# A change to a kernel

A Trainium2 kernel in raw Bass. Each change is traced through the code before it is run; then its result is given, and at the end why.

## The inputs

From the reference program:

~~~python
D_MODEL = 1024
BATCH = 1
SEQ = 256
DEPTH = 2
DEC_BATCH = 1
DEC_SEQ = 256
PAST_LEN = 128
GRID_W = 64
Q_BLOCK = 128
ROPE_THETA = 10000.0
EPS = 1e-6
N_HEADS_A = 8
N_KV_HEADS_A = 2
HEAD_DIM_A = 64
N_HEADS_B = 8
QK_NOPE_DIM = 64
QK_ROPE_DIM = 32
V_DIM_B = 64
Q_LORA = 256
KV_LORA = 128
WIDTH_A = N_HEADS_A * HEAD_DIM_A
WIDTH_B = N_HEADS_B * V_DIM_B
D_MIX = WIDTH_A + WIDTH_B
KV_WIDTH_A = N_KV_HEADS_A * HEAD_DIM_A
D_IN = WIDTH_A + 2 * KV_WIDTH_A + Q_LORA + KV_LORA + QK_ROPE_DIM
D_FF = 2816
CONV_W = 3
N_MOD = 6
kernel_name = "hybrid_gqa_mla_convffn_encoder"
_drawn_inputs = setup_inputs
def setup_inputs(seed: int = 0) -> dict:
    key = jax.random.key(seed)
    ks = jax.random.split(key, 24)
    f32 = jnp.float32
    def nrm(k, shape, scale):
        return jax.random.normal(k, shape, f32) * scale
    def gain(k, shape):
        return 1.0 + 0.02 * jax.random.normal(k, shape, f32)
    return {
        "x_prompt": nrm(ks[0], (BATCH, SEQ, D_MODEL), 1.0),
        "x_sample": nrm(ks[1], (DEC_BATCH, DEC_SEQ, D_MODEL), 1.0),
        "c_prompt": nrm(ks[2], (BATCH, D_MODEL), 1.0),
        "c_sample": nrm(ks[3], (DEC_BATCH, D_MODEL), 1.0),
        "w_ada": nrm(ks[4], (DEPTH, D_MODEL, N_MOD * D_MODEL), 0.02),
        "b_ada": nrm(ks[5], (DEPTH, N_MOD * D_MODEL), 0.01),
        "g_attn": gain(ks[6], (DEPTH, D_MODEL)),
        "w_in": nrm(ks[7], (DEPTH, D_MODEL, D_IN), D_MODEL ** -0.5),
        "g_q_a": gain(ks[8], (DEPTH, HEAD_DIM_A)),
        "g_k_a": gain(ks[9], (DEPTH, HEAD_DIM_A)),
        "g_cq": gain(ks[10], (DEPTH, Q_LORA)),
        "w_uq": nrm(ks[11], (DEPTH, Q_LORA, N_HEADS_B * (QK_NOPE_DIM + QK_ROPE_DIM)), Q_LORA ** -0.5),
        "g_ckv": gain(ks[12], (DEPTH, KV_LORA)),
        "w_ukv": nrm(ks[13], (DEPTH, KV_LORA, N_HEADS_B * (QK_NOPE_DIM + V_DIM_B)), KV_LORA ** -0.5),
        "g_out_a": gain(ks[14], (DEPTH, WIDTH_A)),
        "g_out_b": gain(ks[15], (DEPTH, WIDTH_B)),
        "w_o": nrm(ks[16], (DEPTH, D_MIX, D_MODEL), D_MIX ** -0.5),
        "g_ffn": gain(ks[17], (DEPTH, D_MODEL)),
        "w_up": nrm(ks[18], (DEPTH, D_MODEL, 2 * D_FF), D_MODEL ** -0.5),
        "conv_w": nrm(ks[19], (DEPTH, CONV_W, 2 * D_FF), CONV_W ** -0.5),
        "conv_b": nrm(ks[20], (DEPTH, 2 * D_FF), 0.01),
        "w_down": nrm(ks[21], (DEPTH, D_FF, D_MODEL), D_FF ** -0.5),
        "g_final": gain(ks[22], (D_MODEL,)),
    }
def setup_inputs(seed=0):
    import zlib
    import numpy as np
    out = dict(_drawn_inputs(seed))
    spreads = {}
    factors = {'g_attn': 8.0,
     'g_q_a': 8.0,
     'g_k_a': 8.0,
     'g_cq': 8.0,
     'g_ckv': 6.842,
     'g_out_a': 7.082,
     'g_out_b': 7.209,
     'g_ffn': 5.532,
     'conv_b': 8.0,
     'g_final': 2.821}
    for name, (base, spread) in spreads.items():
        noise = np.random.default_rng([zlib.crc32(name.encode()), seed]).standard_normal(out[name].shape)
        drawn = base * np.exp(spread * noise) if base else spread * noise
        out[name] = __import__('jax').numpy.asarray(drawn.astype(out[name].dtype))
    for name, factor in factors.items():
        out[name] = (out[name] * factor).astype(out[name].dtype)
    return out
~~~

## The kernel

This version passes the check below. Parts that the changes do not touch are left out, as marked.

~~~python
from contextlib import ExitStack
import concourse.bass as bass
import numpy as np
from concourse import mybir
F32 = mybir.dt.float32
F32R = mybir.dt.float32r
ALU = mybir.AluOpType
ACT = mybir.ActivationFunctionType
AX_X = mybir.AxisListType.X
P = 128
D_MODEL = 1024
DEPTH = 2
SEQ = 256
NSEQ = 2
T = NSEQ * SEQ
TT = T // P
KD = D_MODEL // P
# ... lines 18 to 30 left out
N_MOD = 6
# ... lines 32 to 38 left out
CHUNKS = [(C_Q, HEADS * HD, 2), (C_CQ, Q_LORA + KV_LORA + ROT, 2), (C_K, 2 * KV_HEADS * HD, 4)]
S_CHUNK = [0, KD // 2, KD]
LAT_BANK = (2, 3, 2)
SLOT = 1024
RING = 4
GROUPS = [8, 8, 6]
S_IN = 0
S_UQ = S_IN + 10
S_UKV = S_UQ + 2
S_WO = S_UKV + 1
S_FFN = S_WO + KD
# ... lines 50 to 55 left out
SLOTS = _at
assert sum(GROUPS) == FT
# ... lines 58 to 63 left out
PC_CW = PC_BADA + N_MOD * KD
PC_CB = PC_CW + 3 * 2 * FT
NPC = PC_CB + 2 * FT
SHIFT_A, SCALE_A, GATE_A, SHIFT_F, SCALE_F, GATE_F = range(N_MOD)
PAIRS = [("a", s, (p, p + 4)) for s in range(NSEQ) for p in range(4)]
PAIRS += [("b", s, (h, h + 1)) for s in range(NSEQ) for h in range(0, HEADS, 2)]
NP = len(PAIRS)
NA = NP // 2
def pair_tile(j):
    group, _, heads = PAIRS[j]
    return heads[0] if group == "a" else KD // 2 + heads[0] // 2
N_EVENTS = 3 * KD // 2
# ... lines 76 to 102 stand in the diff
ADA_TAKES = {key: n for key, _, n in ADA_PLAN}
ADA_SLOT_AT = [0] * KD + [at for _, at, n in ADA_PLAN for _ in range(n)]
N_ADA = KD * len(ORDER)
assert len(ADA_SLOT_AT) == N_ADA, len(ADA_SLOT_AT)
AHEAD = 2 * RING
def behind(k):
    at = ADA_SLOT_AT[k - ADA_RING]
    if k < KD + ADA_RING:
        return RING + k - KD
    attention = at - at % SLOTS + S_WO - 1
    return min(at + AHEAD, attention + RING + 1) if at <= attention else at + AHEAD
ADA_BEHIND = [behind(k) for k in range(KD, N_ADA)]
ADA_BEHIND = [max(ADA_BEHIND[:k + 1]) for k in range(len(ADA_BEHIND))]
assert ADA_BEHIND[-1] < DEPTH * SLOTS
def plan_banks(L, count):
    use = {}
    def take(key, bank):
        use[key] = (bank, count[bank])
# ... lines 121 to 154 left out
def encoder_kernel(nc, x_t, x_rows, c_t, c_rows, w_slots, shift_slots, ada_slots, params, g_qk, g_fin, tables, q_table, ident_d, y_t):
    ctx = ExitStack()
    with ctx:
        base = [16512]
        def sem(name):
            return ctx.enter_context(nc.semaphore(name))
# ... lines 161 to 176 left out
        ada_raw = put("ada_raw", [P, 4, SLOT])
        c_all = put("c_all", [P, NSEQ, SLOT])
        ada_prod = put("ada_prod", [P, SLOT])
# ... lines 180 to 187 left out
        cact = put("cact", [P, KD, NSEQ])
# ... lines 189 to 192 left out
        ident = put("ident", [P, P])
# ... lines 194 to 203 left out
        rinv = put("rinv", [P, NP, 4])
        va = put("va", [P, TT, KV_HEADS, HD])
        tq = put("tq", [P, SEQ])
        scale1 = put("scale1", [P, KD])
        part = put("part", [P, 2, KD, NSEQ])
        unread = put("unread", [P, 6 * DEPTH + 1])
        assert base[0] <= nc.sbuf_usable_end, base[0]
# ... lines 211 to 221 left out
        prob = put("prob", [P, 2, 4, SEQ], at=at_att)
# ... lines 223 to 229 left out
        shift0 = put("shift0", [P, KD, SLOT], at=at_act)
# ... lines 231 to 233 left out
        x_tok = put("x_tok", [P, TT, D_MODEL], at=at_proj)
        c_row = put("c_row", [P, D_MODEL], at=at_h)[0:NSEQ, :]
# ... lines 236 to 241 stand in the diff
        ps = ctx.enter_context(nc.psum_tensor("ps", [P, 8, 512], F32))
        def qk_stat(r, h0, nh):
# ... lines 244 to 274 left out
        hi_done = sem("hi_done")
        split_done = sem("split_done")
# ... lines 277 to 282 stand in the diff
        full = [sem(f"bank_full{b}") for b in range(8)]
        free = [sem(f"bank_free{b}") for b in range(8)]
# ... lines 285 to 306 left out
        qt_ready = sem("qt_ready")
# ... lines 308 to 311 left out
        s_full = sem("s_full")
        pt_full = sem("pt_full")
# ... lines 314 to 322 stand in the diff
        group_root = sem("group_root")
        on_ready = sem("on_ready")
# ... lines 325 to 340 left out
        def wait_full(eng, L, key, plus=0):
            eng.wait_ge(full[bank(key)], n_use(L, key) + 1 + plus)
        def wait_free(eng, L, key, plus=0):
# ... lines 344 to 356 left out
        block = ctx.enter_context(nc.Block())
        N_LOADS = 1
# ... lines 359 to 366 stand in the diff
                sp.dma_start(w_raw[:, j, :], w_slots[n]).then_inc(raw_landed[j], 16)
            def load_shift(k):
                sp.dma_start(shift0[:, k, :], shift_slots[k]).then_inc(shift0_landed[k], 16)
            def load_x(q):
                sp.dma_start(x[:, 2 * q:2 * q + 2, :], x_t[:, 2 * q:2 * q + 2, :]).then_inc(x_landed[q], 16)
            def load_rows(t):
                sp.dma_start(x_tok[:, t, :], x_rows[:, t, :]).then_inc(rows_landed[t], 16)
            sp.dma_start(cact[:], c_t).then_inc(c_landed, 16)
            sp.dma_start(c_row, c_rows).then_inc(c_landed, 16)
            sp.dma_start(ident[:], ident_d).then_inc(ident_landed, 16)
            load_ada(0, 0)
            sp.dma_start(par[:, 0, 0:PC_FIRST], params[:, 0, 0:PC_FIRST]).then_inc(par_first_landed, 16)
# ... lines 379 to 403 left out
            sp.dma_start(gqk[:], g_qk).then_inc(tables_landed, 16)
            sp.dma_start(tab[:], tables).then_inc(tables_landed, 16)
            sp.dma_start(tq[:], q_table).then_inc(q_table_landed, 16)
            load_x(3)
            load_shift(7)
            sp.dma_start(par[:, 0, PC_FIRST:], params[:, 0, PC_FIRST:]).then_inc(par_landed, 16)
            sp.dma_start(par[:, 1, :], params[:, 1, :]).then_inc(par_landed, 16)
            sp.dma_start(gfin[:], g_fin).then_inc(loaded, 16)
# ... lines 412 to 417 left out
            for s, k0, k1 in stores:
                c = slice(s * SEQ, (s + 1) * SEQ)
                sp.wait_ge(y_done, KD * s + k1)
                sp.dma_start(y_t[:, k0:k1, c], x[:, k0:k1, c]).then_inc(stored, 16)
            sp.wait_ge(stored, 16 * len(stores))
        @block.gpsimd
        def _(pool):
# ... lines 425 to 450 left out
            def head_tables(L):
                if L == 0:
                    pool.wait_ge(tables_landed, 32)
                    nc.gpsimd.tensor_scalar(gqk[:, :, 0, :], gqk[:, :, 0, :], HD ** -0.5, None, ALU.mult)
# ... lines 455 to 457 left out
                for w in range(2):
                    g = gqk[:, L, w:w + 1, :]
                    nc.gpsimd.tensor_tensor(cg(L)[:, w], cos_a, g.broadcast_to([P, 2, HD]), ALU.mult)
                    for f in range(2):
                        nc.gpsimd.tensor_tensor(quarter(sg_t(L)[:, w], f), quarter(sin_a, f),
                                                quarter(g, 1 - f).broadcast_to([P, 2, 2, HD // 4]), ALU.mult)
                nc.gpsimd.drain()
                pool.sem_inc(tables_ready, 1)
            for L in range(DEPTH):
                if L == 0:
                    for n in range(RING):
                        lo_slot(n, n)
                    head_tables(0)
# ... lines 471 to 483 stand in the diff
                    total = (ssum if group == "a" else ssq_b)[:, c]
                    pool.wait_ge(o_done, NP * L + j + 1)
                    if k % 4 == 0:
                        nc.gpsimd.tensor_tensor(total, o_t[:, k, c], o_t[:, k, c], ALU.mult)
                    else:
                        nc.gpsimd.tensor_tensor(o_sq[:, 0, :], o_t[:, k, c], o_t[:, k, c], ALU.mult)
                        nc.gpsimd.drain()
                        nc.gpsimd.tensor_tensor(total, total, o_sq[:, 0, :], ALU.add)
# ... lines 492 to 499 stand in the diff
                        n = L * SLOTS + S_WO + 1 + (i - 2) // 4
                        lo_quarter(n % RING, n, (i - 2) % 4)
                lo_slots(L * SLOTS + S_WO + 4, L * SLOTS + SLOTS)
        @block.tensor
        def _(pe):
            mm = nc.tensor.matmul
            pe.sem_inc(slot_free, RING - 1)
            def slot(L, s):
                pe.wait_ge(split_done, L * SLOTS + s + 1)
                return (L * SLOTS + s) % RING
            def product(out, stat, mov, first, last, release=0):
                hh = mm(out, stat[0], mov[0], start=first, stop=False)
                hl = mm(out, stat[0], mov[1], start=False, stop=False)
# ... lines 513 to 516 left out
                return mm(out, stat[1], mov[0], start=False, stop=last)
            def norm_sums(n, s):
                pe.wait_ge(ssum_ready, 2 * (n - 1) + s + 1)
                for t in range(2):
                    last = mm(ps[:, 6 + s, SEQ + t:SEQ + t + 1], ssum[:, (2 * s + t) * P:(2 * s + t + 1) * P], ones[:, 0:1],
# ... lines 522 to 620 left out
            for L in range(DEPTH):
                if L == 0:
# ... lines 623 to 627 left out
                    pe.wait_ge(c_rows_ready, NSEQ)
                def part(c, j, k, t, out, first, last, release=0):
                    _, width, n = CHUNKS[c]
# ... lines 631 to 700 left out
                for n in range(HEADS):
# ... lines 702 to 704 left out
                    for k in range(2):
                        at = (n % 4 * 2 + k) * P
                        last = product(ps[:, bank(key), :], [r[:, j, at:at + P] for r in (w_hi, w_lo)],
                                       [r[:, k, :] for r in (ct_hi, ct_lo)], k == 0, k == 1,
                                       {0: 2, 4: 1}.get(n, 0) * int(k == 0))
# ... lines 710 to 722 left out
                def expand_keys(p):
                    j = (L * SLOTS + S_UKV) % RING
# ... lines 725 to 727 left out
                            [r[:, j, p * P:p * P + P] for r in (w_hi, w_lo)], [latent(r, 2) for r in range(2)],
                            True, True).then_inc(full[bank(key)], 1)
# ... lines 730 to 735 stand in the diff
                    for q in range(2):
                        last = nc.tensor.transpose(ps[:, QT_BANK, q * P:q * P + P],
                                                   proj[:, 2 * s + q, C_Q + heads[0] * P:C_Q + heads[0] * P + P], ident[:])
                    last.then_inc(qt_full, 1)
                def scores(j):
                    group, s, heads = PAIRS[j]
                    c = slice(s * SEQ, (s + 1) * SEQ)
                    if group == "a":
                        pe.wait_ge(qt_ready, NA * L + j + 1)
                    if j == 0:
                        pe.wait_ge(ka_ready, L + 1)
                        for b, key in enumerate((("kv", 0), "krt")):
                            pe.wait_ge(free[b], n_use(L, key) + 1)
                    elif j == 1:
                        pe.wait_ge(ct_ready, 3 * L + 3)
                    else:
                        pe.wait_ge(exp_ready, 4 * (NP * L + j - 1))
                    if j == NA:
                        pe.wait_ge(krt_ready, L + 1)
                    for q in range(2):
                        if group == "a":
                            parts = [(q_t[:, j % 2, q * P:q * P + P], ka_t[:, c])]
                        else:
                            p, at = heads[0] // 2, s * SEQ + q * P
                            parts = [(qn[:, p, at:at + P], kn[:, p, c]), (qr[:, p, at:at + P], kr_t[:, c])]
                        for n, (st, mv) in enumerate(parts):
                            for u in range(2):
                                r = slice(64 * u, 64 * u + 64)
                                last = mm(ps[:, S_BANK[j % 2] + u, q * SEQ:(q + 1) * SEQ], st[r], mv[r], start=n == 0,
                                          stop=n == len(parts) - 1)
                    last.then_inc(s_full, 1)
                def prob_transposes(j):
                    if j == 0:
# ... lines 769 to 780 stand in the diff
                                if j == 0 and u + q + k == 0:
                                    last.then_inc(slot_free, 1)
                    last.then_inc(pt_full, 1)
                def outputs(j):
                    group, s, heads = PAIRS[j]
                    if j == 0:
# ... lines 787 to 792 stand in the diff
                            v = va[:, 2 * s + k, u, :] if group == "a" else vb[:, 2 * s + k, heads[u], :]
                            last = mm(ps[64 * u:64 * u + 64, O_BANK, 0:SEQ], v, prob_t[:, j % 2, u, k, :],
                                      start=(k == 0), stop=(k == 1))
                    last.then_inc(o_full, 1)
                def group_sums(n):
                    pe.wait_ge(o_summed, (NP - 1) * L + (NA, NA + 4, NP - 1)[n])
                    if n == 0:
                        pe.wait_ge(qt_ready, NA * (L + 1))
                        total = ssum[:]
                    else:
                        pe.wait_ge(on_ready, N_EVENTS * L + KD // 2)
                        total = ssq_b[:, (n - 1) * SEQ:n * SEQ]
                    last = mm(sum_view(n), ones[:], total, start=True, stop=n < 2)
                    if n == 2:
# ... lines 807 to 820 stand in the diff
                        expand_keys(0)
                    if i == 1:
                        expand_keys(1)
                        expand_keys(2)
                    if i == 2:
# ... lines 826 to 839 stand in the diff
                group_sums(2)
                for m in range(2, TAIL):
# ... lines 842 to 845 left out
                for g, n in enumerate(GROUPS):
                    peeled = 0
                    if g == 0:
                        peeled = 1
                        def up_part(s, i, half, k, release):
                            c = slice(s * SEQ, (s + 1) * SEQ)
                            key = ("up", 0, i, half)
                            j = (L * SLOTS + S_UP[0] + 2 * i + half) % RING
# ... lines 854 to 876 left out
                    with pe.Fori(peeled, n // 2) as it:
                        for e in range(2):
                            for half in range(2):
                                key = ("up", g, e, half)
                                pe.wait_ge(split_done, 4 * it + (L * SLOTS + S_UP[g] + 2 * e + half + 1))
# ... lines 882 to 898 left out
        def _(act):
# ... lines 900 to 909 left out
            def make_h(n, s, k0, k1):
# ... lines 911 to 913 left out
                if k0 == 0:
                    act.wait_ge(mod_ready, max(ADA_NUMBER[(L, sc)], ADA_NUMBER[(L, sh)]) + 1)
# ... lines 916 to 950 left out
            def hi_slot(j, n, landed):
                act.wait_ge(slot_free, n + 1)
                act.wait_ge(raw_landed[j], landed)
                nc.scalar.copy(w_hi[:, j, :], w_raw[:, j, :]).then_inc(hi_done, 1)
# ... lines 955 to 958 left out
            def group_roots(L, n):
                act.wait_ge(group_sum, 3 * L + n + 1)
                A(sum_view(n), sum_view(n), ACT.Sqrt, bias=eps[:], scale=1.0 / 512).then_inc(group_root, 1)
            def output_hi(L, e):
                k, c, hi, _ = event(e)
                act.wait_ge(on_ready, N_EVENTS * L + e + 1)
                nc.scalar.copy(hi, o_t[:, k, c]).then_inc(on_hi_ready, 1)
            act.wait_ge(c_landed, 32)
            A(c_row, c_row, ACT.Silu).then_inc(row_ready, 1)
            A(cact[:], cact[:], ACT.Silu).then_inc(c_ready, 1)
# ... lines 969 to 1004 left out
            for L in range(DEPTH):
                for s in range(4 if L > 0 else 5, 7):
                    split_hi(L, s)
                def root_of_heads(b):
                    _, h0, nh = QK_BLOCKS[b]
# ... lines 1010 to 1062 left out
                nc.scalar.copy(kr_t[:], ps[:, bank("krt"), :])
# ... lines 1064 to 1066 left out
                split_hi(L, S_WO + 1)
                def take_values(t):
                    key = ("val", t)
                    wait_full(act, L, key)
                    nc.scalar.copy(vb[:, t].rearrange("p h d -> p (h d)"), ps[:, bank(key), :]).then_inc(free[bank(key)], 1)
                def take_transposes(j):
# ... lines 1073 to 1075 left out
                    nc.scalar.copy(prob_t[:, j % 2, :, :, :],
# ... lines 1077 to 1080 left out
                for i in range(NP + 2):
# ... lines 1082 to 1084 left out
                        take_transposes(i - 2)
                    if i < NP:
                        act.wait_ge(max_ready, NP * L + i + 1)
# ... lines 1088 to 1093 stand in the diff
                        split_hi(L, S_WO + 3)
                    if i == NA + 4:
                        group_roots(L, 0)
                    if NA + 5 <= i < NA + 9:
# ... lines 1098 to 1104 stand in the diff
                for e in range(KD, N_EVENTS):
                    output_hi(L, e)
                for e in range(N_UPD - 4):
                    square(2 * L + 1, e)
                    if e < TAIL:
                        split_hi(L, S_WO + 4 + e)
                norm(2 * L + 1, L, S_WO + KD)
                split_hi(L, S_UP[0] + 4)
                prepare(ACT.Silu)
                for g, n in enumerate(GROUPS):
                    first = sum(GROUPS[:g])
                    with act.Fori(0, n // 2) as it:
                        for e in range(2):
# ... lines 1118 to 1128 left out
                            nc.scalar.copy(a_hi[:, bass.ds(2 * it + e, 1), :], af[:, e:e + 1, :]).then_inc(a_hi_ready, 1)
                            for half in range(2):
                                n0 = L * SLOTS + S_UP[g] + 5 + 2 * e + half
                                hi_slot(n0 % RING, RING * it + n0, 16 * it + 16 * (n0 // RING + 1))
                    if g < len(GROUPS) - 1:
                        with act.Fori(0, KD // 4) as it:
                            for e in range(4):
                                n0 = L * SLOTS + S_DOWN[g] + 5 + e
# ... lines 1137 to 1144 left out
                        norm(2 * L + 2, L, S_DOWN[g] + KD)
        @block.vector
# ... lines 1147 to 1159 stand in the diff
                V.drain()
                if s == NSEQ - 1:
                    dve.sem_inc(ada_used, 1)
                    if j == KD - 1:
                        finish(L, v, mod[:, L, v, :, :])
# ... lines 1165 to 1174 stand in the diff
                    V.tensor_copy(ps[:, 6 + s, :], c_all[:, s, 512 * half:512 * half + 512])
                V.drain()
                c_half[0] = half
            def ada_half_slot(n, q):
                L, v = ORDER[n]
# ... lines 1180 to 1186 stand in the diff
                                               in0=ada_raw[:, q % 4, 512 * t:512 * t + 512], scalar=1.0,
                                               in1=ps[:, 6 + s, :], op0=ALU.mult, op1=ALU.mult,
                                               accum_out=part[:, half, 2 * (q % 4) + t, s:s + 1])
                    V.drain()
                dve.sem_inc(ada_used, 1)
                if q == KD - 1:
                    V.tensor_tensor(mod[:, L, v, :, :], part[:, 0], part[:, 1], ALU.add)
                    V.drain()
                    finish(L, v, mod[:, L, v, :, :])
            def finish(L, v, total):
                m = mod[:, L, v, :, :]
                bias = par[:, L, PC_BADA + v * KD:PC_BADA + (v + 1) * KD]
                V.tensor_tensor(m, total, bias.rearrange("p (k o) -> p k o", o=1).broadcast_to([P, KD, NSEQ]), ALU.add)
                V.drain()
                if v in (SCALE_A, SCALE_F):
                    g0 = PC_GATTN if v == SCALE_A else PC_GFFN
                    V.tensor_scalar(m, m, 1.0, None, ALU.add)
                    V.drain()
                    V.tensor_tensor(m, m, par[:, L, g0:g0 + KD].rearrange("p (k o) -> p k o", o=1).broadcast_to(
                        [P, KD, NSEQ]), ALU.mult)
                    V.drain()
                dve.sem_inc(mod_ready, 1)
# ... lines 1209 to 1211 left out
            def scaled(n, s, k):
# ... lines 1213 to 1216 left out
                V.scalar_tensor_tensor(out=xn[:, k % 4, c], in0=x[:, k, c],
                                       scalar=mod[:, L, (SCALE_A, SCALE_F)[half], k, s:s + 1],
                                       in1=ps[:, 6 + s, 0:SEQ], op0=ALU.mult, op1=ALU.mult).then_inc(xn_ready, 1)
            def residual(n, s, k):
# ... lines 1221 to 1223 left out
                V.scalar_tensor_tensor(out=h_lo[:, k, c], in0=xn[:, k % 4, c],
                                       scalar=mod[:, L, (SHIFT_A, SHIFT_F)[half], k, s:s + 1],
                                       in1=h_hi[:, k, c].bitcast(F32), op0=ALU.add, op1=ALU.subtract).then_inc(h_ready, 1)
# ... lines 1227 to 1278 left out
            def final(s, k0, k1):
                c = slice(s * SEQ, (s + 1) * SEQ)
                if k0 == 0:
                    dve.wait_ge(roots_full, 4 * DEPTH + s + 1)
                    dve.wait_ge(loaded, 16 * N_LOADS)
                for k in range(k0, k1):
                    V.scalar_tensor_tensor(out=x[:, k, c], in0=x[:, k, c], scalar=gfin[:, k:k + 1], in1=ps[:, 6 + s, 0:SEQ],
                                           op0=ALU.mult, op1=ALU.mult).then_inc(y_done, 1)
# ... lines 1287 to 1290 left out
            def output_scaled(L, e):
                k, c, _, _ = event(e)
                V.scalar_tensor_tensor(out=o_t[:, k, c], in0=o_t[:, k, c], scalar=par[:, L, PC_GOUT + k:PC_GOUT + k + 1],
                                       in1=sum_view(e // (KD // 2)), op0=ALU.mult, op1=ALU.mult).then_inc(on_ready, 1)
# ... lines 1295 to 1329 left out
            dve.sem_inc(ada_used, 4)
            def scale_sum(k, s):
                if s == 0:
                    dve.wait_ge(ada_landed[k % 4], 16 * (k // 4 + 1))
# ... lines 1334 to 1338 left out
                if s == NSEQ - 1:
                    dve.sem_inc(ada_used, 1)
# ... lines 1341 to 1360 left out
            for k in range(KD):
                if k % 2 == 0:
                    dve.wait_ge(x_landed[k // 2], 16)
                for s in range(NSEQ):
                    c = slice(s * SEQ, (s + 1) * SEQ)
                    V.scalar_tensor_tensor(out=xn[:, k % 4, c], in0=x[:, k, c], scalar=mod[:, 0, SCALE_A, k, s:s + 1],
                                           in1=ps[:, 6 + s, 0:SEQ], op0=ALU.mult, op1=ALU.mult).then_inc(xn_ready, 1)
# ... lines 1368 to 1379 left out
            for L in range(DEPTH):
# ... lines 1381 to 1434 left out
                ada_at(L, ("in", 1))
# ... lines 1436 to 1438 left out
                for t in range(TT):
                    V.tensor_scalar(proj[:, t, C_CQ:C_CKV], ps[:, 4 + t, C_CQ:C_CKV], st_lat[:, 0, t:t + 1], None, ALU.mult)
                    V.tensor_scalar(proj[:, t, C_CKV:C_KR], ps[:, 4 + t, C_CKV:C_KR], st_lat[:, 0, 4 + t:5 + t], None,
                                    ALU.mult)
# ... lines 1443 to 1445 left out
                for e in range(2):
                    for f in range(2):
                        V.tensor_tensor(rot_view(kr_tmp[:, e::2, :], f), rot_view(kr[:, e::2, :], 1 - f),
                                        rot_view(sin_b[:, e:e + 1, :], f).broadcast_to([P, 2, 2, ROT // 4]), ALU.mult)
                for e in range(2):
                    V.tensor_tensor(kr_cos[:, e::2, :], kr[:, e::2, :], cos_b[:, e:e + 1, :].broadcast_to([P, 2, ROT]),
                                    ALU.mult)
                V.drain()
                for t in range(TT):
# ... lines 1455 to 1466 stand in the diff
                def halves(ap):
                    return ap.rearrange("p (s t) -> p s t", s=NSEQ)
                for p in range(HEADS // 2):
                    key = ("uq", HEADS // 2 + p)
                    wait_full(dve, L, key)
                    V.tensor_tensor(halves(qr[:, p, :]), halves(ps[:, bank(key), :]),
# ... lines 1473 to 1479 stand in the diff
                        dve.wait_ge(s_full, NP * L + j - 1)
                    V.tensor_copy(q_t[:, j % 2, :], ps[:, QT_BANK, 0:SEQ])
                    V.drain()
                    dve.sem_inc(qt_ready, 1)
                def maxima(j):
                    b = S_BANK[j % 2]
                    dve.wait_ge(s_full, NP * L + j + 1)
                    V.tensor_reduce(out=nmx[:, j, :], in_=ps[:, b:b + 2, :].rearrange("p u (q k) -> p (u q) k", q=2),
                                    op=ALU.max, axis=AX_X, negate=True).then_inc(max_ready, 1)
# ... lines 1489 to 1499 left out
                    dve.sem_inc(free[bank(key)], 1)
                def scale_rows(j):
# ... lines 1502 to 1511 stand in the diff
                    o = ps[:, O_BANK, 0:SEQ]
# ... lines 1513 to 1527 stand in the diff
                    if i == 1:
                        take_keys(1)
                    if i >= 1:
                        scale_rows(i - 1)
                    if i == 1:
# ... lines 1533 to 1544 stand in the diff
                        output_scaled(L, 1)
                    if i == NA + 6:
                        output_lo(L, 0)
                        output_scaled(L, 2)
                    if i == NA + 7:
# ... lines 1550 to 1568 left out
                norm(2 * L + 1, lambda m: ("wo", m), lambda i: ("wo_half", i), GATE_A, lambda m: ada_at(L, ("wo", m)))
                c_half[0] = None
                for g, n in enumerate(GROUPS):
                    first = sum(GROUPS[:g])
                    def tile(i, quad):
                        e = i % 2
                        at = 4 * quad + (first + i)
                        for half in range(2):
# ... lines 1577 to 1579 left out
                            for tap, (dst, src) in ((0, (1, 0)), (2, (0, 1))):
                                u3 = u_sb[:, e, half, :].rearrange("p (s t) -> p s t", s=2)
                                p3 = ps[:, b, :].rearrange("p (s t) -> p s t", s=2)
                                V.scalar_tensor_tensor(
                                    out=u3[:, :, dst:dst + SEQ - 1], in0=p3[:, :, src:src + SEQ - 1],
                                    scalar=par[:, L, bass.ds(at + (PC_CW + tap * 2 * FT + half * FT), 1)],
                                    in1=u3[:, :, dst:dst + SEQ - 1], op0=ALU.mult, op1=ALU.add)
# ... lines 1587 to 1590 left out
                        V.tensor_tensor(af[:, e, :], sil[:, e, :], u_sb[:, e, 0, :], ALU.mult)
# ... lines 1592 to 1597 left out
                    for i in range(n):
                        tile(i % 4, i // 4)
                        ada_at(L, ("up", g, i))
                        if g == len(GROUPS) - 1 and i == n - 2:
                            V.memset(ssum[:], 0.0)
                            V.drain()
                    if g < len(GROUPS) - 1:
                        for m in range(KD):
# ... lines 1606 to 1612 stand in the diff
        q = d // 4
        t = np.arange(SEQ)
        pos = np.stack([t // GRID_W, t % GRID_W], -1).astype(np.float32)
        inv = np.float32(THETA) ** (-np.arange(q, dtype=np.float32) / np.float32(q))
        ang = (pos[:, :, None] * inv).astype(np.float32)
        c, s = np.cos(ang), np.sin(ang)
        cos = np.stack([c, c], 2).reshape(2, P, d).transpose(1, 0, 2).reshape(P, 2 * d)
        sin = np.stack([-s, s], 2).reshape(2, P, d).transpose(1, 0, 2).reshape(P, 2 * d)
        out.append(np.stack([cos, sin], 1))
    return np.ascontiguousarray(np.concatenate(out, -1), np.float32)
def _query_table():
    t = _tables().reshape(P, 2, -1)[:, :, 2 * HD:].reshape(P, 2, 2, ROT)
    rope = t.transpose(1, 3, 2, 0).reshape(2 * ROT, SEQ) * np.float32(QK_B ** -0.5)
    return np.concatenate([rope, rope], 0)
def _columns(v, n):
    return np.moveaxis(v.reshape(*v.shape[:-1], n, P), -1, 0)
def _pack(inp):
    f = {k: np.asarray(v) for k, v in inp.items()}
    xs = np.concatenate([f["x_prompt"].reshape(SEQ, D_MODEL), f["x_sample"].reshape(SEQ, D_MODEL)], 0)
    x_t = xs.T.reshape(KD, P, T).transpose(1, 0, 2)
    cs = np.concatenate([f["c_prompt"], f["c_sample"]], 0)
    c_t = cs.reshape(NSEQ, KD, P).transpose(2, 1, 0)
    x_rows = xs.reshape(TT, P, D_MODEL).transpose(1, 0, 2)
    first = f["w_ada"][0].reshape(KD, P, N_MOD, KD, P).transpose(2, 3, 1, 0, 4).reshape(N_MOD, KD, P, SLOT)
    ada = f["w_ada"].reshape(DEPTH, D_MODEL, N_MOD, KD, P).transpose(0, 2, 3, 4, 1)
    shift = first[SHIFT_A]
    ada = ada[[L for L, _ in ORDER], [v for _, v in ORDER]]
    halved = ada.reshape(-1, KD // 2, 2, P, 2, SLOT // 2).transpose(0, 4, 1, 3, 2, 5).copy()
# ... lines 1641 to 1647 stand in the diff
    order = []
    base_cq = wa + 2 * kva
    order += list(range(base_cq, base_cq + Q_LORA + KV_LORA + ROT))
    for p in range(4):
        for g in range(2):
            order += list(range((p + 4 * g) * HD, (p + 4 * g + 1) * HD))
    order += list(range(wa, wa + 2 * kva))
    w_in = w_in[:, :, order]
    for c, (col, width, n) in enumerate(CHUNKS):
        v = w_in[:, :, col:col + width].reshape(DEPTH, KD // n, n, P, width).transpose(0, 1, 3, 2, 4)
        at = S_IN + S_CHUNK[c]
        slots[:, at:at + KD // n, :, 0:n * width] = v.reshape(DEPTH, KD // n, P, n * width)
    v = f["w_uq"].reshape(DEPTH, 2, P, HEADS, QK_B)
    rot = v[..., NOPE:]
    swapped = rot.reshape(*rot.shape[:-1], 2, 2, ROT // 4)[..., ::-1, :].reshape(rot.shape)
    for s, w in enumerate((v[..., :NOPE], np.concatenate([rot, swapped], -1))):
        slots[:, S_UQ + s] = w.reshape(DEPTH, 2, P, HEADS // 2, P).transpose(0, 2, 3, 1, 4).reshape(DEPTH, P, SLOT)
    v = f["w_ukv"].reshape(DEPTH, P, HEADS, 2, HD).transpose(0, 1, 3, 2, 4)
    slots[:, S_UKV] = v.reshape(DEPTH, P, SLOT)
    def by_column_tile(w, k):
        n = w.shape[2] // P
        return w.reshape(DEPTH, k, P, n, P).transpose(0, 3, 2, 1, 4).reshape(DEPTH, n, P, k * P)
    mix = [h * HD + d for p in range(4) for h in (p, p + 4) for d in range(HD)]
    slots[:, S_WO:S_WO + KD] = by_column_tile(f["w_o"][:, mix + list(range(wa, D_MODEL))], KD)
    up = by_column_tile(f["w_up"], KD)
    first = 0
    for g, n in enumerate(GROUPS):
# ... lines 1675 to 1703 left out
~~~

## The check

Each version is built for the chip and then run in the instruction-level simulator with its race detector on. The run must end, and the outputs must be finite and agree with the reference within bounds. A version can fail by a data race, a semaphore race, a deadlock, NaN or inf, wrong values, a read of memory that it has not written, or a refusal by the build. The simulator fills memory that was never written with NaN and refuses most reads of bytes that still belong to an earlier tile. The race detector takes semaphore waits and drains, with what follows from them, as order. Queue order serves between TensorE's matmuls and transposes, except in the row-tile case below; on another engine it does not order a compute instruction's write after an earlier compute instruction's read, whatever the distance. It also counts as data races, when nothing orders them, two engines on one PSUM bank and 32-partition quadrant, reads included; two matmuls from different row tiles of one tiling mode into one bank and quadrant; and two Pool instructions in which different Q7 cores both read or both write the same 16 partitions, the cores being counted from each operand's start partition. A wait on an engine's compute instruction covers its earlier compute instructions. Most reads of SBUF or PSUM bytes last written under another tensor's name are refused, padding included.

## Change 1, to the kernel above

~~~diff
--- before.py
+++ after.py
@@ -76,27 +76,37 @@
 SUM_BANK = (6, 6, 4)
 S_BANK, PT_BANK, QT_BANK, O_BANK = (0, 2), 4, 6, 7
 QK_BLOCKS = [(0, 0, 8), (1, 8, 2)]
-ORDER = [(0, SCALE_A), (0, GATE_A), (0, SHIFT_F), (0, SCALE_F), (0, GATE_F),
+ORDER = [(0, SCALE_A), (0, SCALE_F), (0, GATE_A), (0, SHIFT_F), (0, GATE_F),
          (1, SHIFT_A), (1, SCALE_A), (1, GATE_A), (1, SCALE_F), (1, SHIFT_F), (1, GATE_F)]
-ADA_NUMBER = {v: n for n, v in enumerate(ORDER)}
+READY = [(0, SCALE_A), (0, GATE_A), (0, SHIFT_F), (0, SCALE_F)] + ORDER[4:]
+ADA_NUMBER = {v: n for n, v in enumerate(READY)}
 ADA_RING = 4
+STREAMED = (2, 3)
+N_PE = KD * len(STREAMED)
+STREAM_ENDS = [4 * a + 3 for a in range(len(STREAMED))]
+DVE_SLOTS = [(n, j) for n in range(len(ORDER)) if n not in STREAMED for j in range(KD)]
+K_PE = KD + KD // 2
+def stream(n, j):
+    if n in STREAMED:
+        return K_PE + KD * STREAMED.index(n) + j
+    i = DVE_SLOTS.index((n, j))
+    return i if i < K_PE else i + N_PE
 PC_FIRST = PC_BADA + 2 * KD
-HALVED = (4, 5, 6, 7, 8, 10)
+HALVED = (4, 5, 6, 7, 8, 9, 10)
 def ada_half(n, q):
     return (n + q // 4) % 2
 TAIL = KD - 4
 N_UPD = TAIL + 2 * (KD - TAIL)
 def ada_plan():
-    plan = [(("in", 1), 6, 2), (("in", 2), S_UQ, 2)]
-    plan += [(("unit", i), S_WO - 1, 1) for i in range(NP)]
+    plan = [(("in", 1), 6, 2), (("in", 2), S_UQ, 1), (("in", 3), S_UQ, 1)]
+    plan += [(("stream", i), S_WO - 1, 1) for i in range(N_PE)]
     plan += [(("wo", m), S_WO + m, 1) for m in range(TAIL)]
-    ups = [[1] * 8, [1, 2, 1, 2, 1, 2, 1, 1], [2, 2, 1, 1, 1, 0]]
+    ups = [[1, 2, 1, 2, 1, 2, 1, 2], [2, 2, 1, 2, 1, 2, 1, 2], [2, 2, 2, 2, 1, 0]]
     downs = [[0, 1, 1, 1, 1, 1, 1, 1], [0, 1, 1, 1, 1, 1, 1, 1], [0] * 8]
     for g in range(len(GROUPS)):
         plan += [(("up", g, i), S_UP[g] + 2 * i, n) for i, n in enumerate(ups[g])]
         plan += [(("down", g, m), S_DOWN[g] + m, n) for m, n in enumerate(downs[g])]
     plan = [((0,) + key, at, n) for key, at, n in plan]
-    plan += [((1, "unit", i), SLOTS + S_WO - 1, 1) for i in (7, 8, 9, 10, 11, 13, 14, 15)]
     plan += [((1, "up", 0, i), SLOTS + S_UP[0] + 2 * i, 1) for i in range(GROUPS[0])]
     return plan
 ADA_PLAN = ada_plan()
@@ -236,6 +246,13 @@
         sq_qk = put("sq_qk", [P, TT, HEADS * HD], at=at_o)
         rope_tmp = put("rope_tmp", [P, TT, HEADS * HD], at=at_o + 8192)
         sq_k = proj[:, :, C_V:C_V + P]
+        c_pad = ada_prod[:, 0:KD * 32].rearrange("p (k c) -> p k c", k=KD)
+        sel = scale1[:, 0:NSEQ]
+        def part_sb(h):
+            at = KD * 32 + h % 3 * SEQ
+            return ada_prod[:, at:at + SEQ]
+        def stream_sums(a):
+            return ps[:, O_BANK, SEQ + a * KD * NSEQ:SEQ + (a + 1) * KD * NSEQ]
         u_sb = put("u_sb", [P, 2, 2, T], at=at_proj)
         sil = put("sil", [P, 2, T], at=at_proj + 8192)
         af = put("af", [P, 2, T], at=at_proj + 12288)
@@ -277,6 +294,11 @@
         slot_free = sem("slot_free")
         ada_landed = [sem(f"ada_landed{j}") for j in range(4)]
         ada_used = sem("ada_used")
+        ada_streamed = sem("ada_streamed")
+        c_padded = sem("c_padded")
+        part_full = sem("part_full")
+        part_taken = sem("part_taken")
+        stream_full = sem("stream_full")
         mod_ready = sem("mod_ready")
         c_ready = sem("c_ready")
         c_rows_ready = sem("c_rows_ready")
@@ -314,9 +336,7 @@
         o_full = sem("o_full")
         o_done = sem("o_done")
         pt_ready = sem("pt_ready")
-        rin_ready = sem("rin_ready")
-        first_scaled = sem("first_scaled")
-        second_scaled = sem("second_scaled")
+        rows_scaled = sem("rows_scaled")
         o_summed = sem("o_summed")
         last_sq = sem("last_sq")
         group_sum = sem("group_sum")
@@ -359,8 +379,13 @@
         @block.sync
         def _(sp):
             def load_ada(n_vec, kt):
-                sp.wait_ge(ada_used, 8 * n_vec + kt + 1)
-                sp.dma_start(ada_raw[:, kt % 4, :], ada_slots[8 * n_vec + kt]).then_inc(ada_landed[kt % 4], 16)
+                k = KD * n_vec + kt
+                before = k - ADA_RING
+                if K_PE <= before < K_PE + N_PE:
+                    sp.wait_ge(ada_streamed, before - K_PE + 1)
+                else:
+                    sp.wait_ge(ada_used, ADA_RING + before + 1 - (N_PE if before >= K_PE else 0))
+                sp.dma_start(ada_raw[:, kt % 4, :], ada_slots[k]).then_inc(ada_landed[kt % 4], 16)
             def load_slot(n):
                 j = n % RING
                 sp.wait_ge(raw_free, n + 1)
@@ -471,13 +496,6 @@
                 lo_slots(L * SLOTS + (RING if L == 0 else 0), L * SLOTS + S_WO + 1)
                 if L + 1 < DEPTH:
                     head_tables(L + 1)
-                def scale_rows(j):
-                    pool.wait_ge(rin_ready, NP * L + j + 1)
-                    for c in (2, 3):
-                        nc.gpsimd.tensor_scalar(prob[:, j % 2, c, :], prob[:, j % 2, c, :], rinv[:, j, c:c + 1], None,
-                                                ALU.mult)
-                    nc.gpsimd.drain()
-                    pool.sem_inc(second_scaled, 1)
                 def add_squares(j):
                     group, s, _ = PAIRS[j]
                     k, c = pair_tile(j), slice(s * SEQ, (s + 1) * SEQ)
@@ -492,8 +510,6 @@
                     nc.gpsimd.drain()
                     pool.sem_inc(o_summed, 1)
                 for i in range(NP + 1):
-                    if i < NP:
-                        scale_rows(i)
                     if i >= 2:
                         add_squares(i - 2)
                     if 2 <= i < 14:
@@ -730,6 +746,8 @@
                 def fill(j):
                     _, s, heads = PAIRS[j]
                     pe.wait_ge(qt_ready, NA * L + j)
+                    if L == 0 and j >= 3:
+                        pe.wait_ge(part_taken, j - 2)
                     if j == 0:
                         key = ("uq", QT_BANK)
                         pe.wait_ge(free[QT_BANK], n_use(L, key) + 1)
@@ -769,12 +787,9 @@
                         for p in (1, 2):
                             pe.wait_ge(free[bank(("key", p))], n_use(L, ("key", p)) + 1)
                     pe.wait_ge(pt_ready, NP * L + j)
+                    pe.wait_ge(rows_scaled, NP * L + j + 1)
                     for u in range(2):
-                        if u == 1:
-                            pe.wait_ge(second_scaled, NP * L + j + 1)
                         for q in range(2):
-                            if u == 0:
-                                pe.wait_ge(first_scaled, 2 * (NP * L + j) + q + 1)
                             for k in range(2):
                                 last = nc.tensor.transpose(ps[:, PT_BANK + u, k * SEQ + q * P:k * SEQ + q * P + P],
                                                            prob[:, j % 2, 2 * u + q, k * P:k * P + P], ident[:])
@@ -787,6 +802,8 @@
                         pe.wait_ge(va_ready, 2 * L + 2)
                         pe.wait_ge(free[O_BANK], n_use(L, ("key", 3)) + 1)
                     pe.wait_ge(o_done, NP * L + j)
+                    if L == 0 and j < 4 * len(STREAMED):
+                        stream_select(j)
                     pe.wait_ge(pt_ready, NP * L + j + 1)
                     for k in range(2):
                         for u in range(2):
@@ -807,14 +824,35 @@
                         pe.wait_ge(last_sq, L + 1)
                         last = mm(sum_view(n), ones[:], o_sq[:, 1, :], start=False, stop=True)
                     last.then_inc(group_sum, 1)
+                def stream_products(h):
+                    if h == 0:
+                        pe.wait_ge(c_padded, 1)
+                    if h + 2 < NA:
+                        pe.wait_ge(qt_ready, h + 3)
+                    pe.wait_ge(part_taken, h)
+                    for r in range(2):
+                        k = K_PE + 2 * h + r
+                        pe.wait_ge(ada_landed[k % 4], 16 * (k // 4 + 1))
+                        for g in range(4):
+                            last = mm(ps[32 * g:32 * g + 32, QT_BANK, 0:SEQ], c_pad[:, 4 * r + g, :],
+                                      ada_raw[:, k % 4, g * SEQ:(g + 1) * SEQ], start=r == 0, stop=r == 1)
+                        last.then_inc(ada_streamed, 1)
+                    pe.sem_inc(part_full, 1)
+                def stream_select(h):
+                    pe.wait_ge(part_taken, h + 1)
+                    for f in range(2):
+                        at = h % 4 * 2 * NSEQ + f * NSEQ
+                        last = mm(stream_sums(h // 4)[:, at:at + NSEQ], part_sb(h)[:, f * P:f * P + P], sel, start=True,
+                                  stop=True)
+                    last.then_inc(stream_full, 1)
                 expand_values(0)
                 fill(0)
                 expand_values(1)
                 for i in range(NP + 3):
+                    if i < NP:
+                        scores(i)
                     if i + 1 < NA:
                         fill(i + 1)
-                    if i < NP:
-                        scores(i)
                     if i == 0:
                         expand_values(2)
                         expand_values(3)
@@ -826,14 +864,15 @@
                         expand_keys(3)
                     if i == NP + 1:
                         out_part(L, 0, (0, 1))
+                        group_sums(1)
                     if 0 <= i - 2 < NP:
                         prob_transposes(i - 2)
+                    if L == 0 and 0 <= i - 1 < 4 * len(STREAMED):
+                        stream_products(i - 1)
                     if 0 <= i - 3:
                         outputs(i - 3) if i < NP + 2 else None
                     if i == NA + 3:
                         group_sums(0)
-                    if i == NP - 1:
-                        group_sums(1)
                 out_part(L, 0, (2, 3))
                 outputs(NP - 1)
                 out_part(L, 1, range(KD // 2))
@@ -1088,6 +1127,11 @@
                         for c in range(4):
                             A(prob[:, i % 2, c, :], ps[:, S_BANK[i % 2] + c // 2, (c % 2) * SEQ:(c % 2 + 1) * SEQ],
                               ACT.Exp, bias=nmx[:, i, c:c + 1], accum_out=rsum[:, i, c:c + 1]).then_inc(exp_ready, 1)
+                    if L == 0 and 0 <= i - 1 < 4 * len(STREAMED):
+                        act.wait_ge(part_full, i)
+                        if i - 1 >= 3:
+                            act.wait_ge(stream_full, i - 3)
+                        nc.scalar.copy(part_sb(i - 1), ps[:, QT_BANK, 0:SEQ]).then_inc(part_taken, 1)
                     if i == 4:
                         split_hi(L, S_WO + 2)
                     if i == 8:
@@ -1098,7 +1142,7 @@
                         output_hi(L, i - NA - 5)
                     if i == NP:
                         prepare(ACT.Sqrt)
-                        group_roots(L, 1)
+                group_roots(L, 1)
                 for e in range(KD // 2, KD):
                     output_hi(L, e)
                 group_roots(L, 2)
@@ -1147,13 +1191,16 @@
         def _(dve):
             V = nc.vector
             taken = [KD]
+            def landed(n, j):
+                dve.wait_ge(ada_landed[j % 4], 16 * (stream(n, j) // 4 + 1))
             def ada_at(L, key):
                 for _ in range(ADA_TAKES.get((L,) + key, 0)):
-                    (ada_half_slot if taken[0] // KD in HALVED else ada_slot)(taken[0] // KD, taken[0] % KD)
+                    n, j = DVE_SLOTS[taken[0]]
+                    (ada_half_slot if n in HALVED else ada_slot)(n, j)
                     taken[0] += 1
             def ada_part(n, j, s):
                 if s == 0:
-                    dve.wait_ge(ada_landed[j % 4], 16 * (2 * n + j // 4 + 1))
+                    landed(n, j)
                 L, v = ORDER[n]
                 V.scalar_tensor_tensor(out=ada_prod[:], in0=ada_raw[:, j % 4, :], scalar=1.0, in1=c_all[:, s, :],
                                        op0=ALU.mult, op1=ALU.mult, accum_out=mod[:, L, v, j, s:s + 1])
@@ -1165,10 +1212,6 @@
             def ada_slot(n, j):
                 for s in range(NSEQ):
                     ada_part(n, j, s)
-            def ada_step(L, i, s):
-                if ADA_TAKES.get((L, "unit", i), 0):
-                    ada_part(taken[0] // KD, taken[0] % KD, s)
-                    taken[0] += s
             c_half = [None]
             def silu_to_psum(half):
                 for s in range(NSEQ):
@@ -1180,7 +1223,7 @@
                 half = ada_half(n, q)
                 if c_half[0] != half:
                     silu_to_psum(half)
-                dve.wait_ge(ada_landed[q % 4], 16 * (2 * n + q // 4 + 1))
+                landed(n, q)
                 for t in range(2):
                     for s in range(NSEQ):
                         V.scalar_tensor_tensor(out=ada_prod[:, 512 * s:512 * s + 512],
@@ -1455,12 +1498,14 @@
                     dve.sem_inc(free[4 + t], 1)
                 four = [r[:].rearrange("p t (o d) -> p t o d", o=1).broadcast_to([P, TT, 4, ROT]) for r in (kr_cos, kr_tmp)]
                 V.tensor_tensor(kr_pad[:], four[0], four[1], ALU.add).then_inc(kr_ready, 1)
+                ada_at(L, ("in", 2))
                 for i in range(2):
                     latent_lo(i)
                 rotate(1)
                 scale_heads(1)
                 for b in range(2):
                     dve.sem_inc(free[b], 1)
+                ada_at(L, ("in", 3))
                 latent_lo(2)
                 if L == 0:
                     dve.wait_ge(q_table_landed, 16)
@@ -1473,7 +1518,18 @@
                                     tq[:].rearrange("p (o t) -> p o t", o=1).broadcast_to([P, NSEQ, SEQ]), ALU.mult)
                     V.drain()
                     dve.sem_inc(free[bank(key)], 1)
-                ada_at(L, ("in", 2))
+                def pad_c():
+                    V.memset(c_pad, 0.0)
+                    V.tensor_reduce(out=sel, in_=ident[:].rearrange("p (j c) -> p c j", j=4)[:, 0:NSEQ, :], op=ALU.add,
+                                    axis=AX_X)
+                    V.drain()
+                    V.tensor_copy(c_pad[:, :, 0:NSEQ], cact[:])
+                    V.drain()
+                    dve.sem_inc(c_padded, 1)
+                def take_stream(a):
+                    dve.wait_ge(stream_full, 4 * (a + 1))
+                    L, v = ORDER[STREAMED[a]]
+                    finish(L, v, stream_sums(a).rearrange("p (k s) -> p k s", s=NSEQ))
                 def take_fill(j):
                     dve.wait_ge(qt_full, NA * L + j + 1)
                     if j >= 2:
@@ -1502,10 +1558,9 @@
                     dve.wait_ge(exp_ready, 4 * (NP * L + j + 1))
                     V.reciprocal(rinv[:, j, :], rsum[:, j, :])
                     V.drain()
-                    dve.sem_inc(rin_ready, 1)
-                    for c in range(2):
-                        V.tensor_scalar(prob[:, j % 2, c, :], prob[:, j % 2, c, :], rinv[:, j, c:c + 1], None,
-                                        ALU.mult).then_inc(first_scaled, 1)
+                    V.tensor_tensor(prob[:, j % 2], prob[:, j % 2],
+                                    rinv[:, j, :].rearrange("p (c o) -> p c o", o=1).broadcast_to([P, 4, SEQ]),
+                                    ALU.mult).then_inc(rows_scaled, 1)
                 def take_outputs(j):
                     _, s, _ = PAIRS[j]
                     k, c = pair_tile(j), slice(s * SEQ, (s + 1) * SEQ)
@@ -1513,15 +1568,17 @@
                     dve.wait_ge(o_full, NP * L + j + 1)
                     V.tensor_copy(o_t[:, k, c], o)
                     V.drain()
+                    if L == 0 and j in STREAM_ENDS:
+                        take_stream(STREAM_ENDS.index(j))
                     dve.sem_inc(o_done, 1)
                     if j == NP - 1:
                         V.tensor_tensor(o_sq[:, 1, :], o_t[:, k, c], o_t[:, k, c], ALU.mult).then_inc(last_sq, 1)
                 take_fill(0)
                 for i in range(NP + 1):
+                    if i < NP:
+                        maxima(i)
                     if i + 1 < NA:
                         take_fill(i + 1)
-                    if i < NP:
-                        maxima(i)
                     if i == 0:
                         take_values(3)
                         take_keys(0)
@@ -1533,12 +1590,10 @@
                         take_keys(2)
                     if i == 2:
                         take_keys(3)
-                    if i < NP:
-                        ada_step(L, i, 0)
                     if i >= 3:
                         take_outputs(i - 3)
-                    if i < NP:
-                        ada_step(L, i, 1)
+                    if L == 0 and i in (0,):
+                        pad_c()
                     if i == NA + 5:
                         group_inverse(L, 0)
                         output_scaled(L, 0)
@@ -1606,7 +1661,7 @@
                             update_x(L, ("down", g, m), m, GATE_F, done=False)
                             ada_at(L, ("down", g, m))
                 norm(2 * L + 2, lambda m: ("down", len(GROUPS) - 1, m), lambda i: ("down_half", i), GATE_F, lambda m: None)
-            assert taken[0] == N_ADA, taken
+            assert taken[0] == len(DVE_SLOTS), taken
 def _tables():
     out = []
     for d in (HD, ROT):
@@ -1641,7 +1696,12 @@
     for n in HALVED:
         for q in range(KD):
             ada[n, q] = halved[n, ada_half(n, q), q % 4].reshape(P, SLOT)
-    ada = ada.reshape(-1, P, SLOT).copy()
+    by_rows = f["w_ada"].reshape(DEPTH, 2, 4, P, N_MOD, 4, SEQ).transpose(0, 4, 5, 1, 3, 2, 6)
+    by_rows = by_rows.reshape(DEPTH, N_MOD, KD, P, SLOT)
+    for n in STREAMED:
+        ada[n] = by_rows[ORDER[n]]
+    order = sorted(((stream(n, j), n, j) for n in range(len(ORDER)) for j in range(KD)))
+    ada = np.stack([ada[n, j] for _, n, j in order])
     slots = np.zeros((DEPTH, SLOTS, P, SLOT), np.float32)
     w_in = f["w_in"]
     wa, kva = HEADS * HD, KV_HEADS * HD
~~~

### Trace

1. The diff, in order.
   - Plan: `ORDER` is permuted and `READY`, `STREAMED=(2,3)`, `N_PE=16`, `K_PE=12` and `stream()` appear. `HALVED` gains 9 and the take plan changes.
   - Views: `c_pad` and `part_sb` lie in `ada_prod`, `sel` in `scale1`, and `stream_sums` in PSUM bank 7, columns 256 to 287.
   - Semaphores: five are added, and three row-scaling ones become `rows_scaled`.
   - SP: `load_ada` chooses between `ada_streamed` and `ada_used`.
   - Pool: `scale_rows` goes.
   - PE: `fill` and `scores` swap, `stream_products` and `stream_select` are added, and `group_sums(1)` moves.
   - ACT: a bank 6 copy into `part_sb` is added, and `group_roots(L, 1)` moves.
   - DVE: `landed`, `pad_c`, `take_stream` and one-instruction row scaling come in; `ada_step` goes.
   - Host: the streamed slots are packed by rows.

2. Does the plan total 88? It has 8 first, 4 from "in", 16 stream, 4 "wo", ups 12+13+9, downs 7+7, and 8 in layer 1. The sum is 88, so the assertion holds. DVE takes 88-16=72, which is `len(DVE_SLOTS)`.

3. Do ring slots agree? 12 and 16 are multiples of 4, so `stream(n,j) % 4 == j % 4`. Vector 1 has j=0..3 at stream 8..11 and j=4..7 at 28..31; "wo" takes 0..3 consume the latter. SCALE_F therefore finishes fourth, after both streamed vectors, as `READY` says.

4. Does `load_ada` wait for the right consumer? k=16 has before=12 and waits `ada_streamed >= 1`. k=31 waits for 16. k=32 has before=28 and waits `ada_used >= 4+28+1-16 = 17`, the initial 4 plus 13 DVE uses, which is DVE slot 12. These match. `behind` places k=12 and 13 at slot 14 and k=14 to 31 at slot 17. Slot 17 reuses the raw slot of 13; the lines shown put `split_hi(L, S_WO+1)` ahead of attention, and slots 18 onward are needed only after it. No cycle is visible.

5. Is the arithmetic right? Host slot 2h+r holds `[P, g*256 + col]` for row tile 4r+g. `c_pad[:, 4r+g, :]` is 32 columns wide, with two live. Four matmuls reach partitions 32g..32g+31 of bank 6, accumulating over r. `sel[p,c]` is the sum over j of identity column 32j+c, so it is 1 where p%32==c. Each select output at `h%4*4+2f` is column tile 2(h%4)+f by sequence, the shape that `finish` takes. The values would be right once the operands are complete.

6. Who writes the new operands? `pad_c` zeroes `c_pad`, writes `sel`, drains, copies `cact`, drains and increments `c_padded`; PE waits for it at h=0. The identity has reached DVE transitively, since DVE waited on `qt_full`, set by transposes that use it. `part_sb` occupies columns 256 to 1023 of `ada_prod`, clear of `c_pad`. Its reuse at h=3 waits `stream_full >= 1`, so select 0 has finished. Vector 1's later products into `ada_prod` follow DVE's wait for `stream_full >= 8`.

7. Can bank 7 collide? `outputs(j)` waits `o_done >= NP*L+j` before `stream_select(j)`. `take_stream` reads bank 7 before that j's `o_done` increment, so no PE write overlaps it. The select's `start=True` clears bits, not data, and no group is open there.

8. Can a fill overwrite a partial in bank 6? `products(h)` waits `qt_ready >= h+3`, so fill h+2 is already taken; at h=0 that is fills 0, 1, 2. `fill(3)` waits `part_taken >= 1`, and `fill(7)` waits for 5. After h=7, `outputs(7)` waits `part_taken >= 8` before `group_sums(0)`. That direction is closed.

9. Does the partial reach ACT complete? The producer ends:
   `last.then_inc(ada_streamed, 1)`
   `pe.sem_inc(part_full, 1)`
   The consumer is `act.wait_ge(part_full, i)`, followed at i=1 by `nc.scalar.copy(part_sb(0), ps[:, QT_BANK, 0:SEQ])`. Only `ada_streamed` hangs on a matmul. `part_full` is raised by a separate increment with no drain before it. The Trainium skill, under PSUM, says that a sequencer instruction waits only for earlier instructions to be dispatched; its increment can fire while the matmul is in flight, and it is no completion signal unless put on the matmul or on a drain.

10. Does another wait close that gap? ACT's other wait there, `stream_full >= i-3`, starts at h=3 and concerns select h-3. It names nothing of products h. ACT does not wait on `ada_streamed`. Its `exp` waits for `max_ready` of pair i, which follows `scores(i)`, queued before the products. `take_transposes(i-2)` is earlier too, since `prob_transposes(i-2)` stands before `stream_products(i-1)`. So at h=0, and again at h=1 to 7, ACT may read bank 6 while the r=1 matmuls write its four quadrants. The neighbouring code differs: `pad_c`, `take_fill` and the removed Pool `scale_rows` each drain before a bare increment, and other PE signals use `last.then_inc`.

11. Is there a deadlock in the reordered loop? At DVE iteration i, `maxima(i)` needs `scores(i)`, now ahead of `fill(i+1)` on PE. `take_fill(i+1)` needs that fill, which needs `part_taken >= i-1` from ACT iteration i-1. `products(i-1)` needs `qt_ready >= i+2`, raised before DVE reaches `take_outputs(i-3)`. No cycle forms. `group_sums(1)` at PE iteration 17 needs `on_ready` of four events and `o_summed` of 12, both reachable; ACT takes transpose 15 and then the root.

12. Is row scaling covered? One DVE multiply covers four columns after `reciprocal` and a drain. PE waits `rows_scaled >= NP*L+j+1` before all the transposes, which replaces both old waits.

13. In layer 0's later takes, vector 9 uses halves 1 then 0, matching the host's `ada_half(9,q)`. `c_half` is reset after the "wo" norm, and switching halves rewrites banks 6 and 7 as for the other halved vectors.

14. Weighing: plan, indices, values, buffer reuse and loop order close on printed lines. The open access is ACT's read of bank 6, ordered only by a bare PE increment. It is met first at h=0 in layer 0 and recurs in all eight products. A detector that counts such an increment as covering the earlier matmuls would leave no fault seen here. The expected failure is a data race, a PSUM bank conflict between TensorE and ScalarE.

Verdict before the run: it fails with a data race (chance of passing: 36 in 100).

### Result

The version failed with a data race.

~~~text
PsumBankConflict: PSUM bank conflict (core 0): Activation READ(ps) and the earlier PE WRITE(ps) both use PSUM bank 6, partitions 0-31, and nothing orders them: the earlier instruction is PE instruction #496 and engine Activation is only synchronized with PE instructions through #485.
Prior Instruction I-1807 :  PE Matmult wait:S[ada_landed1]>=64 out=[dt.float32@ps_set+3072:[[4096, 32], [1, 256]]] in=[dt.float32@ada_raw_57_set+1024:[[4096, 128], [1, 256]], dt.float32@ada_prod_59_set+128:[[1024, 128], [1, 32]]] start_tensor_calc=False stop_tensor_calc=True tile_size=(128, 32) tile_position=(0, 0) 
Current Instruction I-6741 : ACT TensorCopy wait:S[part_full]>=1 out=[dt.float32@ada_prod_59_set+256:[[1024, 128], [1, 256]]] in=[dt.float32@ps_set+3072:[[4096, 128], [1, 256]]]  update:S[part_taken]++1
~~~

## Trying a fix

Step 9 found it: I-6741 is the copy into `part_sb(0)`, admitted by `part_full>=1`, while I-1807 (PE #496) is the r=1, g=0 matmul on bank 6, partitions 0-31. ACT is ordered only through #485. It needs the completion count that `ada_streamed` already carries.

~~~diff
--- before.py
+++ after.py
@@ -297,5 +297,4 @@
         ada_streamed = sem("ada_streamed")
         c_padded = sem("c_padded")
-        part_full = sem("part_full")
         part_taken = sem("part_taken")
         stream_full = sem("stream_full")
@@ -838,5 +837,4 @@
                                       ada_raw[:, k % 4, g * SEQ:(g + 1) * SEQ], start=r == 0, stop=r == 1)
                         last.then_inc(ada_streamed, 1)
-                    pe.sem_inc(part_full, 1)
                 def stream_select(h):
                     pe.wait_ge(part_taken, h + 1)
@@ -1129,5 +1127,5 @@
                               ACT.Exp, bias=nmx[:, i, c:c + 1], accum_out=rsum[:, i, c:c + 1]).then_inc(exp_ready, 1)
                     if L == 0 and 0 <= i - 1 < 4 * len(STREAMED):
-                        act.wait_ge(part_full, i)
+                        act.wait_ge(ada_streamed, 2 * i)
                         if i - 1 >= 3:
                             act.wait_ge(stream_full, i - 3)
~~~

For h = i-1, products 0 to h give 2(h+1) = 2i increments of `ada_streamed`, each on a g=3 matmul. The wait therefore covers all eight matmuls of h and the earlier ones. PE increments the semaphore in order, so SP's lower waits stay sound, and no wait is added to PE. The remaining risk is a fault hidden behind this first report, such as a left-out reader of `scale1` or `cact`; the printed bank 6 and 7 hand-offs look closed. Chance of passing: 80 in 100.

The patched version passed the check.

The run confirms the count 2i and the order it gives. The three edits ran only together, and the patched version was not run on a chip. The patch cures the fault: it supplies the missing completion order, adds no wait to PE and gives up no part of the change. Draining PE before the signal of `part_full` would supply the same order. The risk named for left-out readers of `scale1` or `cact` did not appear.

## Why change 1 failed

The deciding rule is the one that step 9 takes from the Trainium skill's PSUM page: a sequencer increment waits only for dispatch of earlier instructions, and the message agrees. Before the change ACT had no such copy out of bank 6 in this loop, and the fills there reached DVE through `last.then_inc(qt_full, 1)`, which hangs on a transpose.

A chip may be harmed too: by the same page, overlapping PE and ACT access to one bank and quadrant raises `PSUM_COLLISION`, and the colliding read mostly returns wrong data. Not run on a chip.

The trace in hindsight. The forecast was right. Steps 9 and 10 decided it, and both hold there. Step 10's remark that other PE signals use `last.then_inc` passes over the starting credit `pe.sem_inc(slot_free, RING - 1)`, a bare increment that reports no matmul. Recounts hold: 8+4+16+4+34+14+8 = 88 takes, 72 for DVE, `ada_used` 17 for k=32. By step 3's rule that the ring slot is the stream index modulo 4, k=13 lies in `ada_raw` slot 1, which matches the message's `ada_landed1`. The result settles step 14's doubt whether the detector counts a bare PE increment, with no drain and no wait covering them before it, as covering earlier matmuls: it does not. The patched version leaves what steps 4 to 8 and 11 to 13 examine untouched, apart from the wait that admits ACT's copy, and the run met no fault there. Step 4 leaned on left-out split lines.

To carry over. When a change hands data from a compute engine to another engine, as here a PSUM bank from TensorE, check that the increment waited on is attached to the last instruction that touches the data or to a later instruction of that engine's datapath, or comes with or after a drain, or after a wait of that engine that covers that instruction; a separate `sem_inc` with no drain and no such wait before it does not cover that instruction.
